# A change to a kernel

A Trainium2 kernel in Tile for eight cores. Each change is traced through the code before it is run; then its result is given, and at the end why.

## The inputs

From the reference program:

~~~python
D_MODEL = 1024
BATCH = 1
SEQ = 256
DEPTH = 1
ATTN_HEADS = 8
ATTN_HEAD_DIM = 64
ATTN_WIDTH = ATTN_HEADS * ATTN_HEAD_DIM
MOBA_BLOCK = 256
MOBA_TOP_K = 3
Q_BLOCK = 128
MLSTM_HEADS = 4
MLSTM_HEAD_DIM = 128
MLSTM_WIDTH = MLSTM_HEADS * MLSTM_HEAD_DIM
MLSTM_CHUNK = 128
CONV_WIDTH = 4
FFN_HIDDEN = -(-8 * D_MODEL // (3 * 256)) * 256
NORM_EPS = 1e-6
IN_SPLITS = (ATTN_WIDTH, ATTN_WIDTH, ATTN_WIDTH,
             MLSTM_WIDTH, MLSTM_WIDTH, MLSTM_WIDTH, MLSTM_WIDTH,
             MLSTM_HEADS, MLSTM_HEADS, D_MODEL, D_MODEL)
IN_WIDTH = sum(IN_SPLITS)
kernel_name = 'hybrid_moba_mlstm_swiglu'
_drawn_inputs = setup_float32
def setup_float32(seed: int = 0) -> dict:
    key = jax.random.key(0)
    ks = jax.random.split(key, 16)
    f32 = jnp.float32
    nrm = lambda k, shp: jax.random.normal(k, shp, f32)
    return {
        'x': nrm(ks[0], (BATCH, SEQ, D_MODEL)),
        'mix_norm_g': 1.0 + 0.02 * nrm(ks[1], (DEPTH, D_MODEL)),
        'w_in': nrm(ks[2], (DEPTH, D_MODEL, IN_WIDTH)) * D_MODEL ** -0.5,
        'conv_qk': nrm(ks[3], (DEPTH, CONV_WIDTH, 2 * MLSTM_WIDTH)) * CONV_WIDTH ** -0.5,
        'b_igate': 0.1 * nrm(ks[4], (DEPTH, MLSTM_HEADS)),
        'b_fgate': jnp.linspace(3.0, 6.0, MLSTM_HEADS, dtype=f32)[None, :] + 0.1 * nrm(ks[5], (DEPTH, MLSTM_HEADS)),
        'mlstm_norm_g': 1.0 + 0.02 * nrm(ks[6], (DEPTH, MLSTM_WIDTH)),
        'w_out_attn': nrm(ks[7], (DEPTH, ATTN_WIDTH, D_MODEL)) * ATTN_WIDTH ** -0.5,
        'w_out_mlstm': nrm(ks[8], (DEPTH, MLSTM_WIDTH, D_MODEL)) * MLSTM_WIDTH ** -0.5,
        'w_o': nrm(ks[9], (DEPTH, D_MODEL, D_MODEL)) * D_MODEL ** -0.5,
        'ffn_norm_g': 1.0 + 0.02 * nrm(ks[10], (DEPTH, D_MODEL)),
        'w_ffn_gate': nrm(ks[11], (DEPTH, D_MODEL, FFN_HIDDEN)) * D_MODEL ** -0.5,
        'w_ffn_up': nrm(ks[12], (DEPTH, D_MODEL, FFN_HIDDEN)) * D_MODEL ** -0.5,
        'w_ffn_down': nrm(ks[13], (DEPTH, FFN_HIDDEN, D_MODEL)) * FFN_HIDDEN ** -0.5,
        'final_norm_g': 1.0 + 0.02 * nrm(ks[14], (D_MODEL,)),
    }
def setup_float32(seed=0):
    import zlib
    import numpy as np
    out = dict(_drawn_inputs(seed))
    spreads = {}
    factors = {'mix_norm_g': 2.738,
     'b_igate': 64.0,
     'mlstm_norm_g': 5.43,
     'ffn_norm_g': 4.402,
     'final_norm_g': 8.265}
    for name, (base, spread) in spreads.items():
        noise = np.random.default_rng([zlib.crc32(name.encode()), seed]).standard_normal(out[name].shape)
        drawn = base * np.exp(spread * noise) if base else spread * noise
        out[name] = jnp.asarray(drawn.astype(out[name].dtype))
    for name, factor in factors.items():
        out[name] = (out[name] * factor).astype(out[name].dtype)
    return out
def setup_inputs():
    return {k: jnp.asarray(v).astype(jnp.bfloat16) for k, v in setup_float32(0).items()}
~~~

## The kernel

This version passes the check below. Lines that stand in the diff are not repeated here, as marked.

~~~python
from concourse import bass, mybir
BF = mybir.dt.bfloat16
F32 = mybir.dt.float32
A = mybir.AluOpType
F = mybir.ActivationFunctionType
AX = mybir.AxisListType
ALL8 = ("core_a", "core_b", "hbm")
P = 128
NEG = -1.0e30
EPS = 1e-6
def input_shard_spec():
    return {
        "w_out_attn": (None, None, ALL8),
        "w_out_mlstm": (None, None, ALL8),
        "w_o": (None, None, ALL8),
        "w_ffn_gate": (None, None, ALL8),
        "w_ffn_up": (None, None, ALL8),
        "w_ffn_down": (None, ALL8, None),
    }
def kernel(tc, ins, outs):
    nc = tc.nc
    out = outs[0]
    x = ins["x"][0]
    w_in = ins["w_in"][0]
    sb = tc.sbuf_pool(name="sb", bufs=1)
    ps_cm = tc.psum_pool(name="ps", bufs=7)
    ph_cm = tc.psum_pool(name="ph", bufs=1)
    with sb as sb, ps_cm as ps, ph_cm as ph, tc.manual_schedule():
        def T(name, shape, dt=BF):
            return sb.tile(shape, dt, name=name)
        def PS(name):
            return ps.tile([P, 512], F32, name=name, tag="ps")
        mm = nc.tensor.matmul
        H = [slice(0, P), slice(P, 256)]
        def kp(ap):
            return ap.rearrange("(k p) n -> p k n", p=P)
        xt = [T(f"xt{i}", [P, 1024]) for i in range(2)]
        vecA, vecB, vecC = T("vecA", [8, P]), T("vecB", [4, 2, P]), T("vecC", [17, P])
        wif = T("wif", [P, 8, 8])
        bias_if = T("bias_if", [P, 8])
# ... lines 41 to 64 stand in the diff
                mm(d[:], lhsT=onesb[:, 0:P], rhs=onesb[:], start=True, stop=True)
        keep_warm(7)
        pid = nc.partition_id()
        hm = (pid >= 4)
        m_id = pid % 4
        head_off = pid * P + hm * 1024
# ... lines 71 to 78 stand in the diff
        nc.sync.dma_start(out=vecC[0:8, :], in_=ins["ffn_norm_g"][0].rearrange("(k p) -> k p", p=P))
        nc.sync.dma_start(out=vecC[8:16, :], in_=ins["final_norm_g"].rearrange("(k p) -> k p", p=P))
        nc.sync.dma_start(out=vecC[16:17, :], in_=ins["mlstm_norm_g"][0:1, bass.ds(m_id * P, P)])
        nc.sync.dma_start(out=wga[:], in_=kp(w_in[:, bass.ds(pid * P + 3592, P)]))
        nc.sync.dma_start(out=wgm[:], in_=kp(w_in[:, bass.ds(pid * P + 4616, P)]))
# ... lines 84 to 90 stand in the diff
        wd = ins["w_ffn_down"][0]
        def halves(nm, shape, dt=BF):
# ... lines 93 to 105 stand in the diff
                cc.wait_inc(cc.sems[k], 16, acquire=[dst])
            def bc_rows(dst, cols, n=2):
                for i in range(n):
                    mm(dst[:, i * P:(i + 1) * P], lhsT=cols[:, i:i + 1].broadcast_to([P, P]), rhs=identf[:], start=True, stop=True)
            junk = T("junk", [P, 1024])
            ss1, rs1 = T("ss1", [P, 2], F32), T("rs1", [P, 2], F32)
            vA = T("vA", [P, 8], F32)
            hT = T("hT", [P, 8, 256])
            rbc = T("rbc", [P, 256], F32)
# ... lines 115 to 133 stand in the diff
                    mm(dst, lhsT=w[:, k, :], rhs=hT[:, k, :], start=(k == 0), stop=(k == 7))
            def proj_gates():
                proj_T(pgt[:, 0:256], wga)
                proj_T(pgt[:, 256:512], wgm)
            xres = T("xres", [P, 2, P])
            with tc.If(pid < 4) as cmp:
                bT = [T(f"bT{h}", [P, 384]) for h in range(2)]
                it = T("it", [P, 384])
                slt, sl2 = T("slt", [P, 8], F32), T("sl2", [P, 2], F32)
                nc.gpsimd.iota(it[:, 0:128], pattern=[[1, 128]], base=0, channel_multiplier=0, allow_small_or_imprecise_dtypes=True)
                nc.gpsimd.iota(it[:, 128:384], pattern=[[1, 256]], base=0, channel_multiplier=0, allow_small_or_imprecise_dtypes=True)
                for h in range(8):
                    nc.gpsimd.memset(slt[:, h:h + 1], 2.0 ** -(h + 1))
                nc.gpsimd.tensor_copy(sl2[:], slt[:, bass.ds(m_id * 2, 2)])
                nc.gpsimd.tensor_tensor(rs1[:], ss1[:], nhalf[:], op=A.pow)
                qz = [T(f"qz{h}", [P, 256]) for h in range(2)]
                vz = [T(f"vz{h}", [P, 2, P]) for h in range(2)]
                kT = T("kTa", [P, 256])
                for h in range(2):
                    nc.vector.memset(qz[h][:], 0.0)
                    nc.vector.memset(vz[h][:], 0.0)
                for h in range(2):
                    nc.vector.tensor_scalar(bT[h][:], it[:], sl2[:, h:h + 1], None, op0=A.mult)
                    for c in (0, 256):
                        nc.gpsimd.affine_select(out=bT[h][:, c:c + P], in_=bT[h][:, c:c + P], compare_op=A.is_ge, fill=NEG,
                                                base=0, pattern=[[-1, P]], channel_multiplier=1)
                for i in range(2):
                    nc.gpsimd.tensor_copy(xres[:, i, :], xt[i][:, bass.ds(pid * P, P)])
                prb, pq, pk, pvv = PS("prb"), PS("pq"), PS("pk"), PS("pvv")
                proj_T(pq[:, 0:256], wq)
                bc_rows(prb, rs1)
                proj_T(pk[:, 0:256], wk)
                nc.scalar.copy(rbc[:], prb[:, 0:256])
                nc.scalar.activation(wz[:], eps_t[:], F.Exp)
                for h in range(2):
                    r = slice(h * 64, h * 64 + 64)
                    nc.vector.scalar_tensor_tensor(qz[h][r, :], pq[r, 0:256], 0.125, rbc[r, :], op0=A.mult, op1=A.mult)
                nc.vector.tensor_tensor(kT[:], pk[:, 0:256], rbc[:], op=A.mult)
                S = [PS("S") for h in range(2)]
                for h in range(2):
                    mm(S[h][:, 0:384], lhsT=ident[:], rhs=bT[h][:], start=True, stop=False)
                    mm(S[h][:, 0:128], lhsT=qz[h][:, 0:128], rhs=kT[:, 0:128], start=False, stop=False)
                    mm(S[h][:, 128:384], lhsT=qz[h][:, 128:256], rhs=kT[:], start=False, stop=True)
                for i in range(2):
                    for k in range(8):
                        mm(pvv[:, H[i]], lhsT=hT[:, k, H[i]], rhs=wv[:, k, :], start=(k == 0), stop=(k == 7))
                nmx, sme, rse = T("nmx", [P, 4], F32), T("sme", [P, 4], F32), T("rse", [P, 4], F32)
                Pm = [T(f"Pm{h}", [P, 384]) for h in range(2)]
                PT = [T(f"PT{h}", [P, 384]) for h in range(2)]
                rng = (slice(0, 128), slice(128, 384))
                po = PS("po")
                for i in range(2):
                    for h in range(2):
                        c = i * 2 + h
                        nc.vector.tensor_reduce(nmx[:, c:c + 1], S[h][:, rng[i]], axis=AX.X, op=A.max, negate=True)
                        nc.scalar.activation(Pm[h][:, rng[i]], S[h][:, rng[i]], F.Exp, bias=nmx[:, c:c + 1], accum_out=sme[:, c:c + 1])
                    for h in range(2):
                        nc.vector.tensor_scalar(vz[h][:, i, h * 64:h * 64 + 64], pvv[:, i * P + h * 64:i * P + h * 64 + 64],
                                                rs1[:, i:i + 1], None, op0=A.mult)
                    for h in range(2):
                        c = i * 2 + h
                        nc.vector.reciprocal(rse[:, c:c + 1], sme[:, c:c + 1])
                        nc.vector.tensor_scalar(Pm[h][:, rng[i]], Pm[h][:, rng[i]], rse[:, c:c + 1], None, op0=A.mult)
                        pp = PS("pp")
                        for j in ((0,), (1, 2))[i]:
                            mm(pp[:, j * P:(j + 1) * P], lhsT=Pm[h][:, j * P:(j + 1) * P], rhs=ident[:], start=True, stop=True)
                        if h:
                            nc.scalar.copy(PT[h][:, rng[i]], pp[:, rng[i]])
                        else:
                            nc.vector.tensor_copy(PT[h][:, rng[i]], pp[:, rng[i]])
                    if i == 0:
                        for h in range(2):
                            mm(po[:, 0:128], lhsT=vz[h][:, 0, :], rhs=PT[h][:, 0:128], start=(h == 0), stop=(h == 1))
                    else:
                        po = PS("po")
                        for h in range(2):
                            for j in range(2):
                                mm(po[:, 0:128], lhsT=vz[h][:, j, :], rhs=PT[h][:, (1 + j) * P:(2 + j) * P],
                                   start=(h == 0 and j == 0), stop=(h == 1 and j == 1))
                    nc.vector.tensor_copy(y_my[i][:], po[:, 0:128])
                proj_gates()
            with cmp.Else():
                m = m_id
                tri = T("tri", [P, P], F32)
                maskT = T("maskT", [P, P], F32)
                zr, bif2 = T("zr", [P, 256], F32), T("bif2", [P, 2], F32)
                wif2 = T("wif2", [P, 8, 2])
                pre = [T(f"pre{n}", [P, 259]) for n in range(2)]
                va = T("va", [P, 2, 132])
                dq = [T(f"dq{j}", [P, P]) for j in range(4)]
# ... lines 224 to 231 stand in the diff
                nc.gpsimd.tensor_scalar(bif2[:, 1:2], bias_if[:, bass.ds(m + 4, 1)], -1.0, None, op0=A.mult)
# ... lines 233 to 262 stand in the diff
                mm(pF[:, 0:2], lhsT=tri[:], rhs=sp[:], start=True, stop=False)
                mm(pF[:, 1:2], lhsT=onesf[:], rhs=sp[:, 0:1], start=False, stop=True)
                ac, na, Fc = T("ac", [P, 2], F32), T("na", [P, 2], F32), T("Fc", [P, 2], F32)
                nc.vector.scalar_tensor_tensor(na[:], ic[:], -1.0, pF[:, 0:2], op0=A.mult, op1=A.subtract)
# ... lines 267 to 274 stand in the diff
                for j in range(4):
                    mm(pc[0][:, 0:256], lhsT=dq[j][:], rhs=pre[0][:, j:j + 256], start=(j == 0), stop=(j == 3))
                nc.vector.tensor_tensor(pre[1][:, 3:259], pk[:, 0:256], rbc[:], op=A.mult)
                nM = T("nM", [P, 256], F32)
                nc.vector.tensor_tensor_scan(nM[:], zr[:], pa[:, 0:256], 0.0, op0=A.add, op1=A.min)
                for j in range(4):
                    mm(pc[1][:, 0:256], lhsT=dk[j][:], rhs=pre[1][:, j:j + 256], start=(j == 0), stop=(j == 3))
                th = [T(f"th{n}", [P, 256], F32) for n in range(2)]
                q2, k2 = T("zq", [P, 256]), T("zk", [P, 256])
                for n in range(2):
                    nc.scalar.activation(th[n][:], pc[n][:, 0:256], F.Tanh, scale=0.5)
                    nc.vector.scalar_tensor_tensor((q2, k2)[n][:], th[n][:], 1.0, pc[n][:, 0:256], op0=A.add, op1=A.mult)
                W, em = T("W", [P, 384], F32), T("em", [P, 384], F32)
                nc.gpsimd.tensor_tensor(em[:, 0:128], nM[:, 0:128], maskT[:], op=A.add)
                nc.gpsimd.tensor_tensor(em[:, 256:384], nM[:, 128:256], maskT[:], op=A.add)
                nc.scalar.activation(W[:, 0:128], em[:, 0:128], F.Exp, bias=ac[:, 0:1])
                nc.scalar.activation(W[:, 128:256], nM[:, 128:256], F.Exp, bias=ac[:, 0:1])
                nc.scalar.activation(W[:, 256:384], em[:, 256:384], F.Exp, bias=ac[:, 1:2])
                pvo, psc, pm = [PS("pvv"), PS("poo")], PS("psc"), PS("pm")
                tho = T("tho", [P, 2, P], F32)
                for i in range(2):
# ... lines 296 to 307 stand in the diff
                nc.vector.scalar_tensor_tensor(Pt[:, 0:128], psc[:, 0:128], 0.25 * 128 ** -0.5, W[:, 0:128], op0=A.mult, op1=A.mult)
                nc.vector.scalar_tensor_tensor(Pt[:, 128:384], psc[:, 128:384], 0.25 * 128 ** -0.5, W[:, 128:384], op0=A.mult, op1=A.mult)
                e2 = T("e2", [P, 2], F32)
                nc.vector.tensor_tensor(e2[:], pm[:, 0:2], Fc[:], op=A.add)
                nc.vector.tensor_scalar(e2[:], e2[:], 40.0, None, op0=A.min)
                nc.scalar.activation(e2[:], e2[:], F.Exp, scale=2.0)
# ... lines 314 to 320 stand in the diff
                mm(pn[1][:, 0:129], lhsT=Pt[:, 256:384], rhs=va[:, 1, 0:129], start=False, stop=True)
                proj_gates()
# ... lines 323 to 345 stand in the diff
                nc.gpsimd.tensor_copy(dst[0:1, 0, 0:1], mark)
                nc.sync.dma_start(out=dst[:, :, 0:352], in_=src)
# ... lines 348 to 354 stand in the diff
            gF = T("gF", [P, 8, 32], F32)
            for c in range(2):
                w = slice(c * 256, c * 256 + 256)
                nc.vector.tensor_tensor(tg[:, w], pgt[:, w], rbc[:], op=A.mult)
                nc.scalar.activation(tg[:, w], tg[:, w], F.Tanh, scale=0.5)
            pxr = PS("pxr")
            for i in range(2):
                mm(pxr[:, H[i]], lhsT=xres[:, i, :], rhs=ident[:], start=True, stop=True)
            mm(pxr[:, 256:272], lhsT=vecC[0:16, :], rhs=ident[0:16, 0:16], start=True, stop=True)
# ... lines 364 to 372 stand in the diff
                pA = PS("pA")
                for k in range(4):
                    mm(pA[:, 0:128], lhsT=wao[:, k, :], rhs=y_all[h][:, k, :], start=(k == 0), stop=(k == 3))
                pM = PS("pM")
                for k in range(4):
                    mm(pM[:, 0:128], lhsT=wmo[:, k, :], rhs=y_all[h][:, 4 + k, :], start=(k == 0), stop=(k == 3))
                nc.vector.scalar_tensor_tensor(ta[:, H[h]], tg[:, h * P:h * P + P], 1.0, pA[:, 0:128], op0=A.add, op1=A.mult)
# ... lines 380 to 409 stand in the diff
            zg, zt, zh = T("zg", [P, 3, 256], F32), T("zt", [P, 3, 256], F32), T("zh", [P, 3, 256], F32)
# ... lines 411 to 471 stand in the diff
            for j in range(2):
                mm(p4[j][:, 0:128], lhsT=ident[:], rhs=x2o[:, 4 * j:4 * j + 4, :], start=True, stop=False)
            for j in range(2):
                w = H[j]
                recv(8 + j, pt_all[j][:])
                for k in range(8):
                    mm(p4[j][:, 0:128], lhsT=ident[:], rhs=pt_all[j][:, k, :], start=False, stop=(k == 7))
# ... lines 479 to 493 stand in the diff
~~~

## The check

Each version is built for the chip and then run in the instruction-level simulator with its race detector on. The run must end, and the outputs must be finite and agree with the reference within bounds. A version can fail by a data race, a semaphore race, a deadlock, NaN or inf, wrong values, a read of memory that it has not written, or a refusal by the build. The simulator fills memory that was never written with NaN and refuses most reads of bytes that still belong to an earlier tile. Tile gives a tile its slot at its first write; tiles of one tag take their slots in the order in which the code first writes them, while other ready work may be reordered; a deadlock over slots is found when the kernel is built.

## Change 1, to the kernel above

~~~diff
--- before.py
+++ after.py
@@ -41,24 +41,24 @@
         nc.scalar.dma_start(out=vecA[:], in_=ins["mix_norm_g"][0].rearrange("(k p) -> k p", p=P))
         for i in range(2):
             nc.sync.dma_start(out=xt[i][:], in_=x[i * P:(i + 1) * P, :])
-        nc.scalar.dma_start(out=bias_if[:, 0:4], in_=ins["b_igate"][0:1, :].broadcast_to([P, 4]))
-        nc.scalar.dma_start(out=bias_if[:, 4:8], in_=ins["b_fgate"][0:1, :].broadcast_to([P, 4]))
-        nc.sync.dma_start(out=wif[:], in_=kp(w_in[:, 3584:3592]))
+        nc.gpsimd.dma_start(out=bias_if[:, 0:4], in_=ins["b_igate"][0:1, :].broadcast_to([P, 4]))
+        nc.gpsimd.dma_start(out=bias_if[:, 4:8], in_=ins["b_fgate"][0:1, :].broadcast_to([P, 4]))
         onesb = T("onesb", [P, 512])
         ident = T("ident", [P, P])
         identf = T("identf", [P, P], F32)
         onesf = T("onesf", [P, P], F32)
         eps_t = T("eps_t", [P, 1], F32)
         nhalf = T("nhalf", [P, 2], F32)
+        nc.vector.memset(eps_t[:], EPS)
         nc.vector.memset(onesb[:], 1.0)
         nc.vector.memset(onesf[:], 1.0)
-        nc.vector.memset(eps_t[:], EPS)
         nc.vector.memset(nhalf[:], -0.5)
         nc.gpsimd.affine_select(out=ident[:], in_=onesb[:, 0:P], compare_op=A.is_equal, fill=0.0, base=0,
                                 pattern=[[-1, P]], channel_multiplier=1)
         nc.gpsimd.affine_select(out=identf[:], in_=onesf[:], compare_op=A.is_equal, fill=0.0, base=0,
                                 pattern=[[-1, P]], channel_multiplier=1)
         wz = T("wz", [P, 1], F32)
+        nc.scalar.activation(wz[:], eps_t[:], F.Softplus)
         def keep_warm(n):
             d = PS("warm")
             for _ in range(n):
@@ -71,8 +71,9 @@
         wq, wk = T("wq", [P, 8, P]), T("wk", [P, 8, P])
         wv, wo_ = T("wv", [P, 8, P]), T("wo_", [P, 8, P])
         wga, wgm = T("wga", [P, 8, P]), T("wgm", [P, 8, P])
+        nc.sync.dma_start(out=wq[:], in_=kp(w_in[:, bass.ds(head_off, P)]))
+        nc.sync.dma_start(out=wif[:], in_=kp(w_in[:, 3584:3592]))
         nc.sync.dma_start(out=vecB[:], in_=ins["conv_qk"][0].rearrange("j (c n) -> j c n", c=2)[:, :, bass.ds(m_id * P, P)])
-        nc.sync.dma_start(out=wq[:], in_=kp(w_in[:, bass.ds(head_off, P)]))
         nc.sync.dma_start(out=wk[:], in_=kp(w_in[:, bass.ds(head_off + 512, P)]))
         nc.sync.dma_start(out=wv[:], in_=kp(w_in[:, bass.ds(head_off + 1024, P)]))
         nc.sync.dma_start(out=wo_[:], in_=kp(w_in[:, bass.ds(head_off + 1536, P)]))
@@ -84,7 +85,6 @@
         wao, wmo, woo = T("wao", [P, 4, P]), T("wmo", [P, 4, P]), T("woo", [P, 8, P])
         nc.sync.dma_start(out=wao[:], in_=kp(ins["w_out_attn"][0]))
         nc.sync.dma_start(out=wmo[:], in_=kp(ins["w_out_mlstm"][0]))
-        nc.sync.dma_start(out=woo[:], in_=kp(ins["w_o"][0]))
         wfg = [T(f"wfg{j}", [P, 4, 384]) for j in range(2)]
         wfu = [T(f"wfu{j}", [P, 4, 352]) for j in range(2)]
         wfd = T("wfd", [P, 3, 1024])
@@ -93,13 +93,14 @@
             return [T(f"{nm}{j}", shape, dt) for j in range(2)]
         y_my, y_all = halves("y_my", [P, P]), halves("y_all", [P, 8, P])
         mg_my, mg_all = halves("mg_my", [P, P]), halves("mg_all", [P, 8, P])
-        x2_my, x2_all = halves("x2_my", [P, P]), T("x2_all", [P, 8, 256])
+        h2_my, h2_all = halves("h2_my", [P, P]), T("h2_all", [P, 8, 256])
+        x2_my, x2o = T("x2_my", [P, 256]), T("x2o", [P, 8, 32])
         sq_my, sq_all = halves("sq_my", [P, 1], F32), halves("sq_all", [P, 8, 1], F32)
         pt_my, pt_all = halves("pt_my", [P, 8, P]), halves("pt_all", [P, 8, P])
-        fo_my, fo_all = T("fo_my", [32, 1024]), T("fo_all", [32, 8, 1024])
-        x2_h = [x2_all[:, :, H[j]] for j in range(2)]
-        shared = [t[:] for t in y_all + mg_all + [x2_all] + sq_all + pt_all + [fo_all]]
-        with tc.collective(replica_groups=[list(range(8))], shared_outs=shared, sems=11) as cc:
+        fo_my, fo_all = T("fo_my", [P, 256]), T("fo_all", [P, 8, 256])
+        h2_h = [h2_all[:, :, H[j]] for j in range(2)]
+        shared = [t[:] for t in y_all + mg_all + [h2_all, x2o] + sq_all + pt_all + [fo_all]]
+        with tc.collective(replica_groups=[list(range(8))], shared_outs=shared, sems=12) as cc:
             def send(k, dst, src):
                 cc.remote_dma_broadcast_einops(dst, src, remote_sem=cc.sems[k], repeat="R p f -> S p R f")
             def recv(k, dst):
@@ -115,19 +116,19 @@
             pv = PS("pv")
             mm(pv[:, 0:8], lhsT=vecA[:], rhs=ident[0:8, 0:8], start=True, stop=True)
             nc.vector.tensor_copy(vA[:], pv[:, 0:8])
-            nc.scalar.activation(wz[:], eps_t[:], F.Softplus)
             for i in range(2):
                 nc.scalar.activation(junk[:], xt[i][:], F.Square, accum_out=ss1[:, i:i + 1])
             for k in range(8):
                 pt = PS("pt")
                 for i in range(2):
                     mm(pt[:, i * P:(i + 1) * P], lhsT=xt[i][:, k * P:(k + 1) * P], rhs=ident[:], start=True, stop=True)
-                if k in (3, 5, 7):
+                if k in (4, 6, 7):
                     nc.scalar.activation(hT[:, k, :], pt[:, 0:256], F.Copy, scale=vA[:, k:k + 1])
                 else:
                     nc.vector.tensor_scalar(hT[:, k, :], pt[:, 0:256], vA[:, k:k + 1], None, op0=A.mult)
-                if k == 4:
+                if k == 5:
                     nc.vector.tensor_scalar(ss1[:], ss1[:], 1.0 / 1024, EPS, op0=A.mult, op1=A.add)
+            keep_warm(3)
             pgt = ph.tile([P, 512], F32, name="pgt")
             def proj_T(dst, w):
                 for k in range(8):
@@ -224,8 +225,16 @@
                 dk = [T(f"dk{j}", [P, P]) for j in range(4)]
                 vB = T("vB", [P, 8], F32)
                 nrs, hrs1 = T("nrs", [P, 2], F32), T("hrs1", [P, 2], F32)
+                pvb, pg, prb, pq = PS("pvb"), PS("pg"), PS("prb"), PS("pq")
+                for c in range(2):
+                    mm(pvb[:, 4 * c:4 * c + 4], lhsT=vecB[:, c, :], rhs=ident[0:4, 0:4], start=True, stop=True)
+                nc.vector.tensor_copy(vB[:], pvb[:, 0:8])
                 nc.gpsimd.affine_select(out=tri[:], in_=onesf[:], compare_op=A.is_ge, fill=0.0, base=0,
                                         pattern=[[1, P]], channel_multiplier=-1)
+                nc.gpsimd.memset(zr[:], 0.0)
+                for i in range(2):
+                    nc.gpsimd.memset(pre[i][:, 0:3], 0.0)
+                nc.gpsimd.memset(va[:, :, 128:129], 1.0)
                 for j in range(2):
                     nc.gpsimd.tensor_copy(wif2[:, :, j:j + 1], wif[:, :, bass.ds(m + 4 * j, 1)])
                 nc.gpsimd.tensor_copy(bif2[:, 0:1], bias_if[:, bass.ds(m, 1)])
@@ -233,30 +242,25 @@
                 nc.gpsimd.tensor_tensor(rs1[:], ss1[:], nhalf[:], op=A.pow)
                 nc.gpsimd.tensor_scalar(nrs[:], rs1[:], -1.0, None, op0=A.mult)
                 nc.gpsimd.tensor_scalar(hrs1[:], rs1[:], 0.5, None, op0=A.mult)
-                nc.gpsimd.memset(zr[:], 0.0)
+                for j in range(4):
+                    nc.gpsimd.tensor_scalar(dk[j][:], ident[:], vB[:, 4 + j:5 + j], None, op0=A.mult)
                 nc.gpsimd.tensor_scalar(maskT[:], tri[:], 1.0, 1.0e30, op0=A.subtract, op1=A.mult)
                 for i in range(2):
                     nc.gpsimd.tensor_copy(xres[:, i, :], xt[i][:, bass.ds(pid * P, P)])
-                    nc.gpsimd.memset(pre[i][:, 0:3], 0.0)
-                nc.gpsimd.memset(va[:, :, 128:129], 1.0)
-                pvb, pg, prb, pq = PS("pvb"), PS("pg"), PS("prb"), PS("pq")
-                for c in range(2):
-                    mm(pvb[:, 4 * c:4 * c + 4], lhsT=vecB[:, c, :], rhs=ident[0:4, 0:4], start=True, stop=True)
+                bc_rows(prb, rs1)
                 for i in range(2):
                     for k in range(8):
                         mm(pg[:, 2 * i:2 * i + 2], lhsT=hT[:, k, H[i]], rhs=wif2[:, k, :], start=(k == 0), stop=(k == 7))
-                bc_rows(prb, rs1)
                 proj_T(pq[:, 0:256], wq)
                 ic, sp = T("ic", [P, 2], F32), T("sp", [P, 2], F32)
                 for i in range(2):
                     nc.scalar.activation(sp[:, i:i + 1], pg[:, 2 * i + 1:2 * i + 2], F.Softplus, bias=bif2[:, 1:2], scale=nrs[:, i:i + 1])
                 nc.scalar.activation(wz[:], eps_t[:], F.Exp)
-                nc.vector.tensor_copy(vB[:], pvb[:, 0:8])
+                nc.vector.tensor_copy(rbc[:], prb[:, 0:256])
                 for j in range(2):
                     nc.vector.tensor_scalar(dq[j][:], ident[:], vB[:, j:j + 1], None, op0=A.mult)
                 for i in range(2):
                     nc.vector.tensor_scalar(ic[:, i:i + 1], pg[:, 2 * i:2 * i + 1], rs1[:, i:i + 1], bif2[:, 0:1], op0=A.mult, op1=A.add)
-                nc.vector.tensor_copy(rbc[:], prb[:, 0:256])
                 for j in range(2, 4):
                     nc.vector.tensor_scalar(dq[j][:], ident[:], vB[:, j:j + 1], None, op0=A.mult)
                 pF, pk, pa = PS("pF"), PS("pk"), PS("pa")
@@ -267,8 +271,6 @@
                 nc.vector.tensor_tensor(pre[0][:, 3:259], pq[:, 0:256], rbc[:], op=A.mult)
                 nc.vector.tensor_tensor(ac[:], ic[:], pF[:, 0:2], op=A.add)
                 nc.vector.tensor_copy(Fc[:], pF[:, 0:2])
-                for j in range(4):
-                    nc.vector.tensor_scalar(dk[j][:], ident[:], vB[:, 4 + j:5 + j], None, op0=A.mult)
                 proj_T(pk[:, 0:256], wk)
                 bc_rows(pa, na)
                 pc = [PS("pc") for n in range(2)]
@@ -296,12 +298,14 @@
                     for k in range(8):
                         mm(pvo[0][:, H[i]], lhsT=hT[:, k, H[i]], rhs=wv[:, k, :], start=(k == 0), stop=(k == 7))
                 for i in range(2):
-                    mm(pm[:, i:i + 1], lhsT=nM[0:1, H[i]], rhs=onesf[0:1, 0:1], start=True, stop=True)
+                    for k in range(8):
+                        mm(pvo[1][:, H[i]], lhsT=hT[:, k, H[i]], rhs=wo_[:, k, :], start=(k == 0), stop=(k == 7))
+                vN = T("vN", [P, 1], F32)
+                mm(pm[:, 4:5], lhsT=vecC[:], rhs=ident[0:17, 16:17], start=True, stop=True)
                 mm(psc[:, 0:256], lhsT=k2[:, 0:128], rhs=q2[:], start=True, stop=True)
                 mm(psc[:, 256:384], lhsT=k2[:, 128:256], rhs=q2[:, 128:256], start=True, stop=True)
                 for i in range(2):
-                    for k in range(8):
-                        mm(pvo[1][:, H[i]], lhsT=hT[:, k, H[i]], rhs=wo_[:, k, :], start=(k == 0), stop=(k == 7))
+                    mm(pm[:, i:i + 1], lhsT=nM[0:1, H[i]], rhs=onesf[0:1, 0:1], start=True, stop=True)
                 for i in range(2):
                     nc.vector.tensor_scalar(va[:, i, 0:128], pvo[0][:, H[i]], rs1[:, i:i + 1], None, op0=A.mult)
                 Pt = T("Pt", [P, 384])
@@ -314,7 +318,6 @@
                 nc.gpsimd.tensor_scalar(e2[:], e2[:], 4 * EPS, None, op0=A.mult)
                 for i in range(2):
                     nc.scalar.activation(tho[:, i, :], pvo[1][:, H[i]], F.Tanh, scale=hrs1[:, i:i + 1])
-                nc.scalar.activation(wz[:], eps_t[:], F.Sqrt)
                 pn = [PS("pn") for i in range(2)]
                 mm(pn[0][:, 0:129], lhsT=Pt[:, 0:128], rhs=va[:, 0, 0:129], start=True, stop=True)
                 mm(pn[1][:, 0:129], lhsT=Pt[:, 128:256], rhs=va[:, 0, 0:129], start=True, stop=False)
@@ -323,23 +326,21 @@
                 us = T("us", [P, 2, P], F32)
                 bst, bag = T("bst", [P, 2, 6], F32), T("bag", [P, 2, 2], F32)
                 d2, sq, hn = T("d2", [P, 2], F32), T("sqm", [P, 2], F32), T("hn", [P, 2, P])
-                vN = T("vN", [P, 1], F32)
-                pvn = PS("pvn")
-                mm(pvn[:, 0:1], lhsT=vecC[:], rhs=ident[0:17, 16:17], start=True, stop=True)
-                nc.vector.tensor_copy(vN[:], pvn[:, 0:1])
-                for i in range(2):
-                    c = slice(i, i + 1)
-                    nc.scalar.activation(d2[:, c], pn[i][:, 128:129], F.Square, scale=2.0 * EPS ** 0.5)
+                for i in range(2):
+                    nc.scalar.activation(d2[:, i:i + 1], pn[i][:, 128:129], F.Square, scale=2.0 * EPS ** 0.5)
+                for i in range(2):
                     nc.vector.scalar_tensor_tensor(us[:, i, :], tho[:, i, :], 1.0, pn[i][:, 0:128], op0=A.add, op1=A.mult)
+                for i in range(2):
                     nc.vector.bn_stats(out=bst[:, i, :], in_=us[:, i, :])
-                    nc.vector.tensor_tensor(d2[:, c], d2[:, c], e2[:, c], op=A.max)
+                nc.vector.tensor_tensor(d2[:], d2[:], e2[:], op=A.max)
+                for i in range(2):
                     nc.vector.bn_aggr(out=bag[:, i, :], in_=bst[:, i, :])
-                    nc.scalar.activation(sq[:, c], bag[:, i, 1:2], F.Sqrt, bias=d2[:, c])
-                for i in range(2):
-                    c = slice(i, i + 1)
+                nc.vector.tensor_tensor(sq[:], bag[:, :, 1], d2[:], op=A.add)
+                nc.gpsimd.tensor_tensor(sq[:], sq[:], nhalf[:], op=A.pow)
+                nc.vector.tensor_copy(vN[:], pm[:, 4:5])
+                for i in range(2):
                     pyt = PS("pyt")
-                    nc.vector.reciprocal(sq[:, c], sq[:, c])
-                    nc.vector.tensor_scalar(hn[:, i, :], us[:, i, :], bag[:, i, 0:1], sq[:, c], op0=A.subtract, op1=A.mult)
+                    nc.vector.tensor_scalar(hn[:, i, :], us[:, i, :], bag[:, i, 0:1], sq[:, i:i + 1], op0=A.subtract, op1=A.mult)
                     mm(pyt[:, 0:128], lhsT=hn[:, i, :], rhs=ident[:], start=True, stop=True)
                     nc.scalar.activation(y_my[i][:], pyt[:, 0:128], F.Copy, scale=vN[:])
             def load_after(dst, mark, src):
@@ -348,7 +349,8 @@
             wg_in, wu_in = kp(ins["w_ffn_gate"][0]), kp(ins["w_ffn_up"][0])
             for j in range(2):
                 send(j, y_all[j][:], y_my[j][:])
-            load_after(wfg[0], y_my[1][0:1, 0:1], wg_in[:, 0:4, :])
+            nc.gpsimd.tensor_copy(woo[0:1, 0, 0:1], y_my[1][0:1, 0:1])
+            nc.sync.dma_start(out=woo[:], in_=kp(ins["w_o"][0]))
             tg = T("tg", [P, 512], F32)
             xrT = T("xrT", [P, 256], F32)
             vC = T("vC", [P, 16], F32)
@@ -364,9 +366,14 @@
             nc.vector.tensor_copy(vC[:], pxr[:, 256:272])
             nc.scalar.copy(xrT[:], pxr[:, 0:256])
             nc.vector.tensor_copy(gF[:], vC[:, 8:16].unsqueeze(2).broadcast_to([P, 8, 32]))
+            g2h = T("g2h", [P, 2], F32)
+            xrg = T("xrg", [P, 256], F32)
+            nc.vector.tensor_copy(g2h[:, 0:1], vC[:, bass.ds(pid, 1)])
+            nc.vector.tensor_scalar(g2h[:, 1:2], vC[:, bass.ds(pid, 1)], 0.5, None, op0=A.mult)
+            nc.vector.tensor_scalar(xrg[:], pxr[:, 0:256], g2h[:, 0:1], None, op0=A.mult)
             for j in range(2):
                 nc.vector.memset(wfg[j][:, :, 352:384], 0.0)
-            keep_warm(4)
+            keep_warm(2)
             ta, tm = T("ta", [P, 256], F32), T("tm", [P, 256], F32)
             for h in range(2):
                 recv(h, y_all[h][:])
@@ -380,30 +387,30 @@
                 nc.vector.scalar_tensor_tensor(tm[:, H[h]], tg[:, 256 + h * P:384 + h * P], 1.0, pM[:, 0:128], op0=A.add, op1=A.mult)
                 nc.vector.tensor_tensor(mg_my[h][:], ta[:, H[h]], tm[:, H[h]], op=A.add)
                 send(2 + h, mg_all[h][:], mg_my[h][:])
-            load_after(wfg[1], mg_my[1][0:1, 0:1], wg_in[:, 4:8, :])
-            for k in range(4):
-                nc.vector.tensor_scalar(wfg[0][:, k, :], wfg[0][:, k, :], vC[:, k:k + 1], None, op0=A.mult)
-            keep_warm(3)
+            load_after(wfg[0], mg_my[1][0:1, 0:1], wg_in[:, 0:4, :])
+            keep_warm(4)
             x2s = T("x2s", [P, 256])
             for h in range(2):
                 recv(2 + h, mg_all[h][:])
                 px = PS("px")
                 for k in range(8):
                     mm(px[:, 0:128], lhsT=woo[:, k, :], rhs=mg_all[h][:, k, :], start=(k == 0), stop=(k == 7))
-                nc.vector.scalar_tensor_tensor(x2_my[h][:], px[:, 0:128], 0.5, xrT[:, H[h]], op0=A.mult, op1=A.add)
-                send(4 + h, x2_h[h], x2_my[h][:])
-                nc.scalar.activation(x2s[:, H[h]], x2_my[h][:], F.Square)
+                nc.vector.scalar_tensor_tensor(h2_my[h][:], px[:, 0:128], g2h[:, 1:2], xrg[:, H[h]], op0=A.mult, op1=A.add)
+                send(4 + h, h2_h[h], h2_my[h][:])
+                nc.vector.scalar_tensor_tensor(x2_my[:, H[h]], px[:, 0:128], 0.5, xrT[:, H[h]], op0=A.mult, op1=A.add)
+                nc.scalar.activation(x2s[:, H[h]], x2_my[:, H[h]], F.Square)
                 pss = PS("pss")
                 mm(pss[:, 0:1], lhsT=x2s[:, H[h]], rhs=onesb[:, 0:1], start=True, stop=True)
                 nc.vector.tensor_copy(sq_my[h][:], pss[:, 0:1])
                 send(6 + h, sq_all[h][:], sq_my[h][:])
+            load_after(wfg[1], h2_my[1][0:1, 0:1], wg_in[:, 4:8, :])
             for j in range(2):
                 load_after(wfu[j], sq_my[1][0:1, 0:1], wu_in[:, 4 * j:4 * j + 4, :])
+            cc.remote_dma_broadcast_einops(x2o[:], x2_my[:].rearrange("p (s t) -> p s t", s=8), remote_sem=cc.sems[11],
+                                           rearrange="R p S f -> S p R f")
             nc.gpsimd.tensor_copy(wfd[0:1, 0, 0:1], sq_my[1][0:1, 0:1])
             nc.sync.dma_start(out=wfd[:, 0:2, :], in_=kp(wd[0:256, :]))
             nc.sync.dma_start(out=wfd[0:96, 2, :], in_=wd[256:352, :])
-            for k in range(4):
-                nc.vector.tensor_scalar(wfg[1][:, k, :], wfg[1][:, k, :], vC[:, 4 + k:5 + k], None, op0=A.mult)
             keep_warm(3)
             s2, rs2 = T("s2", [P, 2], F32), T("rs2", [P, 2], F32)
             r2 = T("r2", [P, 256], F32)
@@ -411,61 +418,70 @@
             hid = T("hid", [P, 3, 256])
             pr2 = ph.tile([P, 512], F32, name="pgt")
             sz = [128, 128, 96]
+            pG = [PS("pG") for h in range(2)]
+            pU = [PS("pU") for mt in range(3)]
+            def gate_part(h, q):
+                for k in range(4):
+                    for mt in range(3):
+                        mm(pG[h][:, mt * P:(mt + 1) * P], lhsT=wfg[q][:, k, mt * P:(mt + 1) * P], rhs=h2_all[:, 4 * q + k, H[h]],
+                           start=(q == 0 and k == 0 and mt == 0), stop=(q == 1 and k == 3 and mt == 2))
+            def up_part(mt, q):
+                n = sz[mt]
+                for k in range(4):
+                    mm(pU[mt][0:n, 0:256], lhsT=wfu[q][:, k, mt * P:mt * P + n], rhs=h2_all[:, 4 * q + k, :],
+                       start=(q == 0 and k == 0), stop=(q == 1 and k == 3))
             for h in range(2):
                 c = slice(h, h + 1)
-                recv(4 + h, x2_h[h])
+                recv(4 + h, h2_h[h])
                 recv(6 + h, sq_all[h][:])
                 nc.vector.tensor_reduce(s2[:, c], sq_all[h][:, :, 0], axis=AX.X, op=A.add)
                 nc.vector.tensor_scalar(s2[:, c], s2[:, c], 1.0 / 1024, EPS, op0=A.mult, op1=A.add)
                 nc.gpsimd.tensor_tensor(rs2[:, c], s2[:, c], nhalf[:, 0:1], op=A.pow)
-                pG = PS("pG")
-                for mt in range(3):
-                    for k in range(8):
-                        mm(pG[:, mt * P:(mt + 1) * P], lhsT=wfg[k // 4][:, k % 4, mt * P:(mt + 1) * P], rhs=x2_all[:, k, H[h]],
-                           start=(k == 0), stop=(k == 7))
+                gate_part(h, 0)
+            for h in range(2):
+                c = slice(h, h + 1)
                 mm(pr2[:, H[h]], lhsT=rs2[:, c].broadcast_to([P, P]), rhs=identf[:], start=True, stop=True)
                 nc.scalar.copy(r2[:, H[h]], pr2[:, H[h]])
+                gate_part(h, 1)
                 rb = r2[:, H[h]].unsqueeze(1).broadcast_to([P, 3, P])
-                nc.vector.tensor_tensor(zg[:, :, H[h]], pG[:, 0:384].rearrange("p (m t) -> p m t", m=3), rb, op=A.mult)
+                nc.vector.tensor_tensor(zg[:, :, H[h]], pG[h][:, 0:384].rearrange("p (m t) -> p m t", m=3), rb, op=A.mult)
                 nc.scalar.activation(zt[:, :, H[h]], zg[:, :, H[h]], F.Tanh, scale=0.5)
                 nc.vector.scalar_tensor_tensor(zh[:, :, H[h]], zg[:, :, H[h]], 0.5, rb, op0=A.mult, op1=A.mult)
-                if h == 0:
-                    for j in range(2):
-                        for k in range(4):
-                            nc.vector.tensor_scalar(wfu[j][:, k, :], wfu[j][:, k, :], vC[:, 4 * j + k:4 * j + k + 1], None, op0=A.mult)
                 nc.vector.scalar_tensor_tensor(zg[:, :, H[h]], zt[:, :, H[h]], 1.0, zh[:, :, H[h]], op0=A.add, op1=A.mult)
             nc.scalar.activation(wz[:], eps_t[:], F.Sqrt)
             for mt in range(3):
+                up_part(mt, 0)
+            for mt in range(3):
                 n = sz[mt]
-                u = PS("pU")
-                for k in range(8):
-                    mm(u[0:n, 0:256], lhsT=wfu[k // 4][:, k % 4, mt * P:mt * P + n], rhs=x2_all[:, k, :], start=(k == 0), stop=(k == 7))
-                nc.vector.tensor_tensor(hid[0:n, mt, :], zg[0:n, mt, :], u[0:n, 0:256], op=A.mult)
+                up_part(mt, 1)
+                nc.vector.tensor_tensor(hid[0:n, mt, :], zg[0:n, mt, :], pU[mt][0:n, 0:256], op=A.mult)
             pd = [PS(f"pd{b}") for b in range(4)]
             def down(b, kt):
                 n = sz[kt]
                 for c in range(2):
                     mm(pd[b][:, c * 256:(c + 1) * 256], lhsT=wfd[0:n, kt, (2 * b + c) * P:(2 * b + c + 1) * P], rhs=hid[0:n, kt, :],
                        start=(kt == 0 and c == 0), stop=(kt == 2 and c == 1))
+            for b in range(2):
+                down(b, 0)
+            for b in range(2):
+                down(b, 1)
             for b in range(4):
-                down(b, 0)
-            for b in range(4):
-                down(b, 1)
+                if b >= 2:
+                    down(b, 0)
+                    down(b, 1)
                 down(b, 2)
                 j = b // 2
                 dst = pt_my[j][:].rearrange("p s (b t) -> p b s t", b=4)[:, 2 * (b % 2):2 * (b % 2) + 2]
                 src = pd[b][:].rearrange("p (b s t) -> p b s t", b=2, s=8)
-                for c in range(2):
-                    if c:
-                        nc.scalar.copy(dst[:, c], src[:, c])
-                    else:
-                        nc.vector.tensor_copy(dst[:, c], src[:, c])
+                if b % 2:
+                    nc.scalar.copy(dst, src)
+                else:
+                    nc.vector.tensor_copy(dst, src)
                 if b % 2:
                     cc.remote_dma_broadcast_einops(pt_all[j][:], pt_my[j][:], remote_sem=cc.sems[8 + j], rearrange="R p S f -> S p R f")
-            x2o = T("x2o", [P, 8, 32])
-            nc.vector.tensor_copy(x2o[:], x2_all[:, :, bass.ds(pid * 32, 32)])
+            recv(11, x2o[:])
             sqf, fg = T("sqf", [P, 256]), T("fg", [P, 256])
-            rt3, rs3 = T("rt3", [32, 1], F32), T("rs3", [32, 1], F32)
+            rt3, rs3 = T("rt3", [P, 1], F32), T("rs3", [P, 1], F32)
             p4 = [PS("p4") for j in range(2)]
             p5 = PS("p5")
             p6 = [PS("p6") for j in range(2)]
@@ -479,15 +495,19 @@
                 nc.scalar.activation(sqf[:, w], p4[j][:, 0:128], F.Square)
                 nc.vector.tensor_tensor(fg[:, w], p4[j][:, 0:128], gF[:, 4 * j:4 * j + 4, :].rearrange("p b t -> p (b t)"), op=A.mult)
             for b in range(8):
-                mm(p5[0:32, 0:1], lhsT=sqf[:, b * 32:(b + 1) * 32], rhs=onesb[:, 0:1], start=(b == 0), stop=(b == 7))
-            for j in range(2):
-                for b in range(4):
-                    c = 4 * j + b
-                    mm(p6[j][0:32, b * P:(b + 1) * P], lhsT=fg[:, c * 32:(c + 1) * 32], rhs=ident[:], start=True, stop=True)
-            nc.scalar.activation(rt3[:], p5[0:32, 0:1], F.Sqrt, bias=eps_t[0:32, :], scale=1.0 / 1024)
+                mm(p5[:, 0:1], lhsT=sqf[:, b * 32:(b + 1) * 32].unsqueeze(1).broadcast_to([P, 4, 32]), rhs=onesb[:, 0:1],
+                   start=(b == 0), stop=(b == 7))
+            for b in range(8):
+                g, i = b // 2, b % 2
+                mm(p6[i][g * 32:(g + 1) * 32, 0:P], lhsT=fg[:, b * 32:(b + 1) * 32], rhs=ident[:], start=True, stop=True,
+                   tile_position=(0, g * 32))
+            nc.scalar.activation(rt3[:], p5[:, 0:1], F.Sqrt, bias=eps_t[:], scale=1.0 / 1024)
             nc.vector.reciprocal(rs3[:], rt3[:])
-            nc.vector.tensor_scalar(fo_my[:, 0:512], p6[0][0:32, :], rs3[:], None, op0=A.mult)
-            nc.scalar.activation(fo_my[:, 512:1024], p6[1][0:32, :], F.Copy, scale=rs3[:])
+            nc.vector.tensor_scalar(fo_my[:, 0:128], p6[0][:, 0:128], rs3[:], None, op0=A.mult)
+            nc.scalar.activation(fo_my[:, 128:256], p6[1][:, 0:128], F.Copy, scale=rs3[:])
             send(10, fo_all[:], fo_my[:])
             recv(10, fo_all[:])
-            nc.sync.dma_start(out=out[0].rearrange("(r p) c -> p r c", p=32), in_=fo_all[:])
+            for g in range(4):
+                eng = (nc.sync, nc.scalar)[g % 2]
+                eng.dma_start(out=out[0, :, g * 256:(g + 1) * 256].rearrange("(r p) c -> p r c", p=32),
+                              in_=fo_all[g * 32:(g + 1) * 32, :, :])
~~~

### Trace

**Step 1, hunks in order.**
1. bias_if DMAs move to the gpsimd queue, the `wif` DMA moves later, the eps_t memset moves first, and the Softplus on `wz` moves up.
2. wq and wif precede vecB on the sync queue.
3. The early `woo` load is removed.
4. `x2_all` becomes `h2_all`; new shared `x2o`; `fo_my`/`fo_all` become 128 partitions; sems 11 to 12.
5. hT engine split is (4,6,7), ss1 scaling at k == 5, and a new keep_warm(3).
6. mLSTM start: pvb/vB earlier, memsets moved, dk on gpsimd, bc_rows before pg, rbc earlier.
7. wo_ projection and the vecC transpose move up; the latter lands in pm[:, 4:5].
8. The mLSTM norm uses pow in place of Sqrt and reciprocal.
9. woo loads after y_my[1]; g2h and xrg are new.
10. w_o stage writes h2_my and x2_my; wfg[0], wfg[1] load later; in-place weight scaling goes; x2o is broadcast on sems[11].
11. FFN is split into gate_part and up_part; pd order and copies change.
12. Final norm runs on 128 partitions, p6 uses tile_position, and the output leaves by four DMAs.

**Step 2, opening.** Does the moved Softplus read unwritten bytes? `nc.vector.memset(eps_t[:], EPS)` is now first among the memsets and `wz` is declared just above. The bias_if DMAs are plain bf16 broadcasts, ordinary for the gpsimd queue. For hT, k = 0 goes to DVE, k = 4 to ACT, k = 5 to DVE, followed by ss1. ss1 comes from the two Squares, which precede all hT work on ACT, so DVE waits on finished ACT work and no cycle forms.

**Step 3, mLSTM start.** `nc.vector.tensor_copy(vB[:], pvb[:, 0:8])` follows two products at columns 0:4 and 4:8. The second start clears bits, not data. dk on gpsimd reads ident and vB, both in SBUF, and gpsimd waits only for this first DVE copy. The three memsets still precede their readers. `bc_rows(prb, rs1)` reads rs1, whose pow precedes dk on gpsimd.

**Step 4, PSUM slots in the Else.** First writes run pvb, prb, pg, pq, pF, pk, pa: seven. pc[0] is the eighth and pvb is free after the vB copy. pc[1] then needs prb or pg. prb is read by rbc, and pg by sp and ic, all issued before pF's readers. pvv, poo, pm and psc follow; prb/pg, pq, pF and pk have been released by rbc, pre[0], na/ac/Fc and pre[1]. pn[0] and pn[1] need pa and pc[0], whose readers are nM, th and q2; psc's own operands depend on the latter. The pyt tiles come after psc and the others are read. No wait points forward.

**Step 5, the pm bank.** Column 4 gets the mlstm_norm vector: lhsT [17,128], rhs ident[0:17, 16:17], picking row 16. Two later products at columns 0 and 1 have start=True. The Trainium skill's PSUM page says that first_mm clears bits over the bank but leaves the data, so column 4 survives until `tensor_copy(vN[:], pm[:, 4:5])`. All 17 vecC rows are loaded by DMA.

**Step 6, norm arithmetic.** Before: 1/sqrt(var + d2). Now sq = bag[:, :, 1] + d2, then power -0.5 on gpsimd; all operands are [P,2] F32 SBUF. d2 is maxed with e2 first. The value is the same.

**Step 7, scaled residual.** g2h column 0 is vC[:, pid] and column 1 is half of it; h2 = px·0.5·g + x·g = x2·g. Does block pid match? The removed lines scaled block k by vC[:, k], with k the sender rank, and xres uses pid*P. A dynamic pid slice on vector was also used by the removed x2o copy, so the register is not new there. xrg reads pxr on DVE beside the ACT copy; Tile orders same-bank accesses by different engines.

**Step 8, weights.** woo receives a one-element mark, then its DMA, before px. wfg columns 352:384 are zeroed and load_after fills 0:352. With scaling moved into h2, both gate and up see g once.

**Step 9, x2o.** The source is x2_my viewed [P,8,32]; pattern `R p S f -> S p R f` puts sender R's tokens S*32.. in x2o[:, R, :]. This equals the removed slice of x2_all. Both halves of x2_my are written in the h loop before the broadcast. sems[11] has one use and fits sems=12, and `recv(11, x2o[:])` precedes p4. Local data needed by each send never depends on a later receive, so no cross-core cycle arises.

**Step 10, gate accumulation.** For h = 0, q = 0, k = 0: mt = 0 has start and clears the bank; mt = 1, 2 find clear bits and overwrite; k = 1 adds. At q = 1 all add, and stop is at k = 3, mt = 2. pG[0] and pG[1] occupy separate banks, so clearing one does not touch the other. up_part has one region per bank with one start, n = 128, 128, 96. Both h2 halves are received before up_part.

**Step 11, late slots.** pG takes two, pU three, pd[0] and pd[1] two: seven. pd[2] is first written in trip b = 2; pG[0] was read by zg before hid. pd[3] takes pG[1]. p4 (two) and p5 take pU slots, whose hid readers precede down; p6 takes pd[0] and pd[1] after their copies. pr2 reuses ph after the tg readers of pgt. This is not a deadlock.

**Step 12, pd copies.** Both views are [P,2,8,32]. Trip b = 1 writes blocks 2:4 of pt_my[0] and sends; b = 3 does pt_my[1]. Every element is written.

**Step 13, final norm.** lhsT [P,4,32] with step 0 gives M = 128, so p5 partition g*32+t holds token t's sum; eight products accumulate. The remaining question is whether the three-dimensional stationary operand is accepted; its partitions come from dim 0 and later dims are element steps, which the SBUF page allows. For p6, b = 0 is g = 0, i = 0; b = 5 is g = 2, i = 1, partitions 64:96, position (0,64); b = 7 is 96:128, position (0,96). The tensor page asks for the output start to match the column tile, which holds. Each start clears only its own quadrant. All have row tile 0, so no row-tile collision.

**Step 14, output.** fo_my[g*32+t, i*128+c] is dim g*256 + i*128 + c. The DMA for g writes columns g*256..+256 from fo_all[g*32.., r, c] to token r*32+p. The four slices cover out once, with no overlap. fo_all needs 4096 bytes per partition against 16384 before, so space eases.

**Step 15, weighing.** No fault follows from the printed lines. The riskiest new access is the p6 write at quadrant offsets beside the zero-step lhsT of p5; it closes at `tile_position=(0, g * 32)`, matching the output partitions. What doubt remains concerns builder acceptance of those two operands. The forecast is a pass.

Verdict before the run: it passes the check (chance of passing: 84 in 100).

### Result

The version was refused by the build.

~~~text
AssertionError: matmul: the stationary operand (lhsT) lowers to [[256, 128], [0, 4], [1, 32]], which must be a [K, M] pattern with exactly one free dimension (got 3 dims including the partition dim); slice or rearrange lhsT so its free dims merge (the compiler back end: "RHS AP can only have one free dimension")
~~~

## Trying a fix

The message is the build's refusal of a stationary operand that needs exactly one free dimension. Its pattern [[256, 128], [0, 4], [1, 32]] is `sqf[:, b * 32:(b + 1) * 32].unsqueeze(1).broadcast_to([P, 4, 32])`: `sqf` has rows of 256 over 128 partitions, then come four zero-step repeats, then 32 tokens. A zero step followed by a run of 32 cannot merge into one step of 128. Change 1 introduced this in the `p5` product. Step 13 raised the question and answered it wrongly. A repair must still put each token's sum on partition g*32+t. Four products per block, each with the plain 32-column slice, can write the four quadrants, as `p6` does, without another buffer. The other printed stationary operands have one free dimension; `.broadcast_to([P, P])` leaves a single zero step.

~~~diff
--- before.py
+++ after.py
@@ -495,7 +495,8 @@
                 nc.scalar.activation(sqf[:, w], p4[j][:, 0:128], F.Square)
                 nc.vector.tensor_tensor(fg[:, w], p4[j][:, 0:128], gF[:, 4 * j:4 * j + 4, :].rearrange("p b t -> p (b t)"), op=A.mult)
-            for b in range(8):
-                mm(p5[:, 0:1], lhsT=sqf[:, b * 32:(b + 1) * 32].unsqueeze(1).broadcast_to([P, 4, 32]), rhs=onesb[:, 0:1],
-                   start=(b == 0), stop=(b == 7))
+            for g in range(4):
+                for b in range(8):
+                    mm(p5[g * 32:(g + 1) * 32, 0:1], lhsT=sqf[:, b * 32:(b + 1) * 32], rhs=onesb[:, 0:1],
+                       start=(b == 0), stop=(b == 7), tile_position=(0, g * 32))
             for b in range(8):
                 g, i = b // 2, b % 2
~~~

Each stationary operand is now [[256, 128], [1, 32]], and the output starts at partition 0, 32, 64 or 96, matching its column tile. The eight products of one quadrant are issued before the next quadrant's start, which clears only its own quadrant. All 128 rows that `rt3` reads are written, and no buffer or slot is added. The remaining risk is acceptance of `tile_position`, on which `p6` also rests, or a fault in the tail that this refusal hid. Chance of passing: 82 in 100.

The patched version passed the check.

The pass confirms that the plain slices are accepted, that the quadrant writes of `p5` give right values, and that no fault behind the refusal fails this check, though the patched version was not run on a chip. The patch cures the fault and keeps the final norm on 128 partitions. It gives up the one-product replication: 32 products stand for eight. A copy of `sqf` repeated in SBUF would be another place to mend.

## Why change 1 failed

The rule that decides comes from the message: a stationary operand is, without `perf_mode=DoubleRow`, a [K, M] pattern, so its free dims must merge into one stride. Before the change the row sum met this rule, because `p5[0:32, 0:1]` took the plain slice `lhsT=sqf[:, b * 32:(b + 1) * 32]` and the final norm ran on 32 partitions.

On a chip. The build refuses this version, so no program exists and nothing reaches a chip.

The trace in hindsight. Step 13 closed its question about the three-dimensional operand on the SBUF page's statement that partitions come from dim 0 and later dims are element steps. That settles what addresses the operand names. It does not settle how many free dims lhsT may have. Step 15 then named this operand beside the riskiest access and still forecast a pass.

The printed code gave a hint. `lhsT=rs2[:, c].broadcast_to([P, P])` and `lhsT=cols[:, i:i + 1].broadcast_to([P, P])` also repeat with step 0, but over one free dim. The new line alone among the printed products puts a step-0 dim in front of another in lhsT. The other suspect in step 15, the p6 product with `tile_position`, stands unchanged in the patched version.

To carry over. When a change gives a matmul a new stationary operand, broadcast or not, write out lhsT as step and count pairs and check that its free dims merge into one; a step-0 dim that repeats a run of several elements with a nonzero step does not.
